# Earlier loading and combining of the gate rows and the residual input around the last two projection groups

A Trainium2 kernel in raw Bass, reviewed for correctness before it was run.

## The reference

~~~python
import jax, jax.numpy as jnp
from jax import lax
import numpy as np
D_MODEL = 1024
BATCH = 1
SEQ = 128
DEPTH = 1
DEC_BATCH = 1
DEC_SEQ = 512
PAST_LEN = 128
GRID_W = 64
D_RNN = D_MODEL
RNN_HEADS = 16
RNN_BLOCK = D_RNN // RNN_HEADS
RG_CONV_W = 4
RG_C = 8.0
D_CONV = D_MODEL
CONV_K = 31
N_EXPERTS = 16
EC_CAPACITY = 2
D_FF_E = 2 * D_MODEL
D_IN = D_RNN + 2 * D_CONV + 2 * D_MODEL
EPS = 1e-6
kernel_name = 'hybrid_rglru_conformer_ecmoe_diffusion_step'
def rmsnorm(x, g):
    xf = x.astype(jnp.float32)
    y = xf * lax.rsqrt(jnp.mean(xf * xf, axis=-1, keepdims=True) + EPS)
    return (y * g.astype(jnp.float32)).astype(x.dtype)
def layernorm(x, g, b):
    xf = x.astype(jnp.float32)
    mu = jnp.mean(xf, axis=-1, keepdims=True)
    var = jnp.mean(jnp.square(xf - mu), axis=-1, keepdims=True)
    y = (xf - mu) * lax.rsqrt(var + EPS)
    return (y * g.astype(jnp.float32) + b.astype(jnp.float32)).astype(x.dtype)
def dwconv_seq(u, w, b, pad_l, pad_r):
    C = u.shape[-1]
    y = lax.conv_general_dilated(u, w[:, None, :].astype(u.dtype), window_strides=(1,),
                                 padding=[(pad_l, pad_r)],
                                 dimension_numbers=('NWC', 'WIO', 'NWC'),
                                 feature_group_count=C)
    return y + b.astype(u.dtype)
def dwconv_grid_vertical(u, w, b):
    B, L, C = u.shape
    rows = L // GRID_W
    ug = u.reshape(B, rows, GRID_W, C)
    y = lax.conv_general_dilated(ug, w[:, None, None, :].astype(u.dtype), window_strides=(1, 1),
                                 padding=[(CONV_K // 2, CONV_K // 2), (0, 0)],
                                 dimension_numbers=('NHWC', 'HWIO', 'NHWC'),
                                 feature_group_count=C)
    return y.reshape(B, L, C) + b.astype(u.dtype)
def _lru_combine(left, right):
    a1, b1 = left
    a2, b2 = right
    return a1 * a2, a2 * b1 + b2
def rglru_direction(xc, gate_w, gate_b, lam, h0, reverse):
    B, L, R = xc.shape
    xh = xc.reshape(B, L, RNN_HEADS, RNN_BLOCK)
    gates = jnp.einsum('blhi,ghij->gblhj', xh, gate_w.astype(jnp.float32)).reshape(2, B, L, R)
    gates = gates + gate_b.astype(jnp.float32)[:, None, None, :]
    r = jax.nn.sigmoid(gates[0])
    i = jax.nn.sigmoid(gates[1])
    log_a = -RG_C * r * jax.nn.softplus(-lam.astype(jnp.float32))
    a = jnp.exp(log_a)
    bterm = jnp.sqrt(-jnp.expm1(2.0 * log_a)) * (i * xc)
    a_cum, h_zero = lax.associative_scan(_lru_combine, (a, bterm), reverse=reverse, axis=1)
    h = a_cum * h0[:, None, :] + h_zero
    h_last = h[:, 0] if reverse else h[:, -1]
    return h, h_last
def rglru_branch(xr, h0_f, h0_b, conv_w, conv_b, gate_w, gate_b, lam):
    pad_l = RG_CONV_W // 2
    xc = dwconv_seq(xr, conv_w, conv_b, pad_l, RG_CONV_W - 1 - pad_l).astype(jnp.float32)
    h_f, last_f = rglru_direction(xc, gate_w[0], gate_b[0], lam[0], h0_f.astype(jnp.float32), False)
    h_b, last_b = rglru_direction(xc, gate_w[1], gate_b[1], lam[1], h0_b.astype(jnp.float32), True)
    return (h_f + h_b).astype(xr.dtype), last_f, last_b
def conformer_branch(xv, xg, grid, dw_w, dw_b, ln_g, ln_b):
    u = xv * jax.nn.sigmoid(xg)
    if grid:
        u = dwconv_grid_vertical(u, dw_w, dw_b)
    else:
        u = dwconv_seq(u, dw_w, dw_b, CONV_K // 2, CONV_K // 2)
    return jax.nn.silu(layernorm(u, ln_g, ln_b))
def ec_moe(v, w_router, w_e1, w_e3, w_e2):
    B, n, D = v.shape
    cap = EC_CAPACITY * n // N_EXPERTS
    affin = jax.nn.softmax((v @ w_router).astype(jnp.float32), axis=-1)
    g, idx = lax.top_k(jnp.swapaxes(affin, 1, 2), cap)
    xe = jax.vmap(lambda xb, ib: xb[ib])(v, idx)
    hdn = jax.nn.silu(jnp.einsum('becd,edf->becf', xe, w_e1)) * jnp.einsum('becd,edf->becf', xe, w_e3)
    ye = jnp.einsum('becf,efd->becd', hdn, w_e2) * g[..., None].astype(v.dtype)
    out = jax.vmap(lambda ib, yb: jnp.zeros((n, D), yb.dtype).at[ib.reshape(-1)].add(yb.reshape(-1, D)))(idx, ye)
    return out
def trunk_layer(x, mod, h0_f, h0_b, grid, norm1_g, norm2_g, w_in, rnn_conv_w, rnn_conv_b,
                rnn_gate_w, rnn_gate_b, rnn_lambda, w_rnn_out, conv_dw_w, conv_dw_b,
                conv_ln_g, conv_ln_b, w_conv_out, w_out, w_router, w_e1, w_e3, w_e2):
    sh1, sc1, g1, sh2, sc2, g2 = jnp.split(mod[:, None, :].astype(x.dtype), 6, axis=-1)
    u = rmsnorm(x, norm1_g) * (1 + sc1) + sh1
    z = u @ w_in
    xr, xv, xg, ga, gb = jnp.split(z, [D_RNN, D_RNN + D_CONV, D_RNN + 2 * D_CONV,
                                      D_RNN + 2 * D_CONV + D_MODEL], axis=-1)
    y_a, last_f, last_b = rglru_branch(xr, h0_f, h0_b, rnn_conv_w, rnn_conv_b,
                                       rnn_gate_w, rnn_gate_b, rnn_lambda)
    y_b = conformer_branch(xv, xg, grid, conv_dw_w, conv_dw_b, conv_ln_g, conv_ln_b)
    merged = jax.nn.sigmoid(ga) * (y_a @ w_rnn_out) + jax.nn.sigmoid(gb) * (y_b @ w_conv_out)
    x = x + g1 * (merged @ w_out)
    v = rmsnorm(x, norm2_g) * (1 + sc2) + sh2
    x = x + g2 * ec_moe(v, w_router, w_e1, w_e3, w_e2)
    return x, last_f, last_b
def setup_inputs(seed: int = 0) -> dict:
    key = jax.random.key(seed)
    ks = jax.random.split(key, 32)
    f32 = jnp.float32
    nrm = lambda k, shape, s: jax.random.normal(k, shape, f32) * s
    u = jax.random.uniform(ks[12], (DEPTH, 2, D_RNN), f32, minval=0.9, maxval=0.999)
    a0 = u ** (1.0 / RG_C)
    lam = jnp.log(a0) - jnp.log1p(-a0)
    return {
        'x_prompt': nrm(ks[0], (BATCH, SEQ, D_MODEL), 1.0),
        'x_sample': nrm(ks[1], (DEC_BATCH, DEC_SEQ, D_MODEL), 1.0),
        'state_rglru': nrm(ks[2], (DEC_BATCH, DEPTH, 2, D_RNN), 0.5),
        'c': nrm(ks[3], (DEC_BATCH, D_MODEL), 1.0),
        'c_ctx': nrm(ks[4], (D_MODEL,), 1.0),
        'norm1_g': 1.0 + nrm(ks[5], (DEPTH, D_MODEL), 0.02),
        'norm2_g': 1.0 + nrm(ks[6], (DEPTH, D_MODEL), 0.02),
        'w_mod': nrm(ks[7], (DEPTH, D_MODEL, 6 * D_MODEL), 0.5 * D_MODEL ** -0.5),
        'b_mod': nrm(ks[8], (DEPTH, 6 * D_MODEL), 0.01),
        'w_in': nrm(ks[9], (DEPTH, D_MODEL, D_IN), D_MODEL ** -0.5),
        'rnn_conv_w': nrm(ks[10], (DEPTH, RG_CONV_W, D_RNN), RG_CONV_W ** -0.5),
        'rnn_conv_b': nrm(ks[11], (DEPTH, D_RNN), 0.01),
        'rnn_gate_w': nrm(ks[13], (DEPTH, 2, 2, RNN_HEADS, RNN_BLOCK, RNN_BLOCK), RNN_BLOCK ** -0.5),
        'rnn_gate_b': nrm(ks[14], (DEPTH, 2, 2, D_RNN), 0.01),
        'rnn_lambda': lam,
        'w_rnn_out': nrm(ks[15], (DEPTH, D_RNN, D_MODEL), D_RNN ** -0.5),
        'conv_dw_w': nrm(ks[16], (DEPTH, CONV_K, D_CONV), CONV_K ** -0.5),
        'conv_dw_b': nrm(ks[17], (DEPTH, D_CONV), 0.01),
        'conv_ln_g': 1.0 + nrm(ks[18], (DEPTH, D_CONV), 0.02),
        'conv_ln_b': nrm(ks[19], (DEPTH, D_CONV), 0.01),
        'w_conv_out': nrm(ks[20], (DEPTH, D_CONV, D_MODEL), D_CONV ** -0.5),
        'w_out': nrm(ks[21], (DEPTH, D_MODEL, D_MODEL), D_MODEL ** -0.5),
        'w_router': nrm(ks[22], (DEPTH, D_MODEL, N_EXPERTS), D_MODEL ** -0.5),
        'w_e1': nrm(ks[23], (DEPTH, N_EXPERTS, D_MODEL, D_FF_E), D_MODEL ** -0.5),
        'w_e3': nrm(ks[24], (DEPTH, N_EXPERTS, D_MODEL, D_FF_E), D_MODEL ** -0.5),
        'w_e2': nrm(ks[25], (DEPTH, N_EXPERTS, D_FF_E, D_MODEL), D_FF_E ** -0.5),
        'final_norm_g': 1.0 + nrm(ks[26], (D_MODEL,), 0.02),
    }
def reference(x_prompt, x_sample, state_rglru, c, c_ctx, norm1_g, norm2_g, w_mod, b_mod, w_in,
              rnn_conv_w, rnn_conv_b, rnn_gate_w, rnn_gate_b, rnn_lambda, w_rnn_out,
              conv_dw_w, conv_dw_b, conv_ln_g, conv_ln_b, w_conv_out, w_out, w_router,
              w_e1, w_e3, w_e2, final_norm_g):
    x = x_prompt
    bp = x.shape[0]
    zeros_h = jnp.zeros((bp, D_RNN), jnp.float32)
    ctx_states = []
    for l in range(DEPTH):
        lp = (norm1_g[l], norm2_g[l], w_in[l], rnn_conv_w[l], rnn_conv_b[l], rnn_gate_w[l],
              rnn_gate_b[l], rnn_lambda[l], w_rnn_out[l], conv_dw_w[l], conv_dw_b[l],
              conv_ln_g[l], conv_ln_b[l], w_conv_out[l], w_out[l], w_router[l],
              w_e1[l], w_e3[l], w_e2[l])
        mod_ctx = jax.nn.silu(c_ctx)[None, :] @ w_mod[l] + b_mod[l]
        x, last_f, last_b = trunk_layer(x, mod_ctx, zeros_h, zeros_h, False, *lp)
        ctx_states.append(jnp.stack([last_f, last_b], axis=1).astype(x_prompt.dtype))
    y_prompt = rmsnorm(x, final_norm_g)
    new_state_rglru = jnp.stack(ctx_states, axis=1)
    x = x_sample
    for l in range(DEPTH):
        lp = (norm1_g[l], norm2_g[l], w_in[l], rnn_conv_w[l], rnn_conv_b[l], rnn_gate_w[l],
              rnn_gate_b[l], rnn_lambda[l], w_rnn_out[l], conv_dw_w[l], conv_dw_b[l],
              conv_ln_g[l], conv_ln_b[l], w_conv_out[l], w_out[l], w_router[l],
              w_e1[l], w_e3[l], w_e2[l])
        mod = jax.nn.silu(c) @ w_mod[l] + b_mod[l]
        x, _, _ = trunk_layer(x, mod, state_rglru[:, l, 0], state_rglru[:, l, 1], True, *lp)
    y_sample = rmsnorm(x, final_norm_g)
    return (y_prompt, y_sample, new_state_rglru)
_drawn_inputs = setup_inputs
def setup_inputs(seed=0):
    import zlib
    import numpy as np
    out = dict(_drawn_inputs(seed))
    spreads = {}
    factors = {'norm1_g': 5.482,
     'norm2_g': 8.0,
     'rnn_gate_b': 8.0,
     'conv_dw_b': 8.0,
     'conv_ln_g': 8.0,
     'conv_ln_b': 8.0,
     'final_norm_g': 2.781}
    for name, (base, spread) in spreads.items():
        noise = np.random.default_rng([zlib.crc32(name.encode()), seed]).standard_normal(out[name].shape)
        drawn = base * np.exp(spread * noise) if base else spread * noise
        out[name] = __import__('jax').numpy.asarray(drawn.astype(out[name].dtype))
    for name, factor in factors.items():
        out[name] = (out[name] * factor).astype(out[name].dtype)
    return out
~~~

## The kernel before

This version passed the check below.

Parts that the change does not touch are left out, as marked.

~~~python
from contextlib import ExitStack
import concourse.bass as bass
from concourse import mybir
P = 128
D = 1024
KD = D // P
NP, NS = 128, 512
N = NP + NS
NT = N // P
HALF = N // 2
GRID_W = 64
GRID_H = NS // GRID_W
TAPS4 = 4
TAPS31 = 31
MID = TAPS31 // 2
E = 16
FF = 2 * D
KF = FF // P
CAP_P = 2 * NP // E
CAP_S = 2 * NS // E
CAP = CAP_S + CAP_P
DIN = 5 * D
EPS = 1e-6
RG_C = 8.0
S0 = NP + 3
LX = 644
LXP = LX + TAPS4
ALU = mybir.AluOpType
ACT = mybir.ActivationFunctionType
AX = mybir.AxisListType
# ... lines 31 to 34 left out
G_STATE, G_RCB, G_CDB, G_RCW, G_GB, G_LAM, G_CDW, G_NLAM = 0, 2, 3, 4, 8, 12, 14, 45
NG = 47
NCOLS = C_TAB + 8 * NG
SLOT = 4096
NSLOT = 6
WA_OFF = 0
TEMPS = 2 * SLOT
GATE_BANKS = (4, 0, 6, 2)
MOE_SLOTS = [0, 1, 2, 3, 4, 5]
# ... lines 44 to 70 left out
def trunk_layer(nc, a):
# ... lines 72 to 84 left out
    mod_rows = nc.dram_tensor("mod_rows", [4, 6 * D], F32, kind="Internal").ap()
    xn_dram = nc.dram_tensor("xn_dram", [N, D], F32, kind="Internal").ap()
    acc_dram = nc.dram_tensor("acc_dram", [N, D], F32, kind="Internal").ap()
    with ExitStack() as ctx:
        place = {}
        def sb(name, shape, dt=F32):
            place[name] = -(-nc.sbuf_base // 32) * 32
            return ctx.enter_context(nc.sbuf_tensor(name, shape, dt))
        def rounded(name, under, at, *shape):
            return nc.alloc_sbuf_tensor_at(name, [P, *shape], F32R, offset=place[under] + 4 * at)
        def sem(name):
            return ctx.enter_context(nc.semaphore(name))
# ... lines 97 to 133 left out
        ps = ctx.enter_context(nc.psum_tensor("ps", [P, 8, 512], F32))
        turned_merged = ps[:, 5:7, :].rearrange("p b c -> p (b c)")[:, 0:N]
        def flat(t):
            return t[:, :, :].rearrange("p a b -> p (a b)")
        ya_f, cu_f = flat(ya), flat(cu)
        def slot(s, n=1):
            return ring[:, s * SLOT:(s + n) * SLOT]
# ... lines 141 to 155 left out
        at = 16 * LX
        glu = temps(at, 2, N)
        cv = temps(at + 2 * N, 2, N)
        xc = temps(at + 4 * N, 2, LX)
        ln_mu = gw[:, :, :, :].rearrange("p a b c -> p (a b c)")[:, 0:N]
        ln_rs = ring[:, 2 * SLOT:2 * SLOT + N]
        at = 2 * SLOT + D
        merged = ring[:, at:at + NT * D].rearrange("p (t d) -> p t d", t=NT)
        vT = ring[:, at:at + N * KD].rearrange("p (k c) -> p k c", k=KD)
        gate_rows2 = [ring[:, at + NT * D + 512 * t:at + NT * D + 512 * (t + 1)] for t in range(NT)]
        m_hi = rounded("m_hi", "ring", at + NT * D, KD, N)
        y_hi = rounded("y_hi", "ring", at + 2 * NT * D, KD, N)
        u_hi = rounded("u_hi", "xr", 0, KD, N)
        u_lo = rounded("u_lo", "uT", 0, KD, N)
        m_lo = rounded("m_lo", "uT", 0, KD, N)
        a_lo = rounded("a_lo", "ring", WA_OFF, 3, KD, 256)
        a_hi = [rounded(f"a_hi{n}", "ring", c, KD, 256) for n, c in enumerate((6 * D, 22 * D))]
        ya_lo = rounded("ya_lo", "ya", 0, KD, N)
        yb_lo = rounded("yb_lo", "cu", 0, KD, N)
        xn2 = ring[:, at + 2 * NT * D:at + 3 * NT * D].rearrange("p (t d) -> p t d", t=NT)
        b_raw = ring[:, 2 * D:6 * D].rearrange("p (n k c) -> p n k c", n=4, k=2)
        b_lo = rounded("b_lo", "ring", 2 * D, 4, 2, 512)
        b_hi = [rounded(f"b_hi{n}", "ring", c, 2, 512) for n, c in enumerate((0, D, 6 * D, 7 * D))]
        gate_rows = [flat(sg)[:, 0:512], flat(sg)[:, 512:1024], flat(xpad)[:, 0:512], flat(xpad)[:, 512:1024], flat(vecs)]
        xn1 = cu_f.rearrange("p (t d) -> p t d", t=NT)
        mod_row = ya_f[0:4, 0:2 * D]
        mod_lo = rounded("mod_lo", "ring", 0, 4, 2, 2 * D)
        mod_hi = rounded("mod_hi", "ring", 4 * SLOT, 2, 2, 2 * D)
        g1b = cu_f[:, 0:2 * D].rearrange("p (s d) -> p s d", s=2)
        bias1 = cu_f[:, 2 * D:3 * D]
        bias2 = cu_f[:, 3 * D:4 * D]
        g1b_lo = ya_f[:, D:3 * D].rearrange("p (s d) -> p s d", s=2)
        g2b_lo = ya_f[0:CAP, 3 * D:4 * D]
        prod = cu_f[:, 4 * D:5 * D].rearrange("p (b c) -> p b c", b=2)
        g2b = ya_f[0:CAP, 0:D]
        xe = ya_f[0:CAP, D:2 * D]
        ye = ya_f[0:CAP, 2 * D:3 * D]
        xeT = ya_f[:, 3 * D:3 * D + KD * CAP].rearrange("p (k c) -> p k c", k=KD)
        xe_hi = rounded("xe_hi", "ya", 3 * D + KD * CAP, KD, CAP)
        xe_lo = rounded("xe_lo", "ya", 3 * D, KD, CAP)
        h_hi = rounded("h_hi", "cu", 3 * D, KF, CAP)
        h_lo = rounded("h_lo", "sg", 0, KF, CAP)
        w_hi = [rounded("w_hi0", "uT", 0, 4, D), rounded("w_hi1", "xr", 0, 4, D)]
        ring_lo = rounded("ring_lo", "ring", 0, NSLOT, 4, D)
        hs = cu_f[0:CAP, 0:FF]
        gf = cu_f[:, 2 * D:3 * D]
        vec_loaded = sem("vec_loaded")
        x_loaded = sem("x_loaded")
        wr_loaded = sem("wr_loaded")
        consts_ready = sem("consts_ready")
        cols_turned = sem("cols_turned")
        cols_ready = sem("cols_ready")
        c_loaded = sem("c_loaded")
        c_turned = sem("c_turned")
        silu_ready = sem("silu_ready")
        silu_split = sem("silu_split")
        exp_lam_ready = sem("exp_lam_ready")
        decay_ready = sem("decay_ready")
        mod_loaded = [sem(f"mod_loaded{s}") for s in range(8)]
        mod_hi_ready = sem("mod_hi_ready")
        mod_split = sem("mod_split")
        mod_used = sem("mod_used")
        mod_row_ready = sem("mod_row_ready")
        mod_row_stored = sem("mod_row_stored")
        mod_tiled = sem("mod_tiled")
        mod_turned = sem("mod_turned")
# ... lines 222 to 251 left out
        lru_done = sem("lru_done")
        last_turned = sem("last_turned")
        last_ready = sem("last_ready")
        state_stored = sem("state_stored")
        ln_summed = sem("ln_summed")
        ln_centred = sem("ln_centred")
        ln_squared = sem("ln_squared")
        ln_sq_used = sem("ln_sq_used")
        ln_var = sem("ln_var")
        ln_root = sem("ln_root")
        ln_scaled = sem("ln_scaled")
        a_hi_ready = sem("a_hi_ready")
        a_split = sem("a_split")
        x_reloaded = sem("x_reloaded")
        piece_loaded = [sem(f"piece_loaded{n}") for n in range(4)]
        piece_hi = sem("piece_hi")
        piece_split = sem("piece_split")
        piece_used = sem("piece_used")
        tile_done = sem("tile_done")
        gate_ready = sem("gate_ready")
        m_ready = sem("m_ready")
        y_hi_ready = sem("y_hi_ready")
        y_split = sem("y_split")
        u_hi_ready = sem("u_hi_ready")
        u_split = sem("u_split")
        yb_hi_ready = sem("yb_hi_ready")
        yb_split = sem("yb_split")
        mt_turned = sem("mt_turned")
        mt_hi_ready = sem("mt_hi_ready")
        mt_split = sem("mt_split")
        rows_loaded = sem("rows_loaded")
        rows_ready = sem("rows_ready")
        x2_ready = sem("x2_ready")
        ssq2_ready = sem("ssq2_ready")
        ms2_ready = sem("ms2_ready")
        root2_ready = sem("root2_ready")
        r2_ready = sem("r2_ready")
        xn2_ready = sem("xn2_ready")
        rows_stored = sem("rows_stored")
        vt_turned = sem("vt_turned")
        vt_dve = sem("vt_dve")
        vt_act = sem("vt_act")
        logit_done = sem("logit_done")
        lg_ready = sem("lg_ready")
        lg_turned = sem("lg_turned")
        max_ready = sem("max_ready")
        exp_ready = sem("exp_ready")
        soft_ready = sem("soft_ready")
        soft_turned = sem("soft_turned")
        top_ready = sem("top_ready")
        top_turned = sem("top_turned")
        idx_ready = sem("idx_ready")
        w_loaded = [sem(f"w_loaded{s}") for s in range(NSLOT)]
        unit_hi = sem("unit_hi")
        unit_split = sem("unit_split")
        unit_used = sem("unit_used")
        xe_modulated = sem("xe_modulated")
        xe_hi_ready = sem("xe_hi_ready")
        h_hi_ready = sem("h_hi_ready")
        xe_loaded = sem("xe_loaded")
        xe_turned = sem("xe_turned")
# ... lines 313 to 332 left out
        GROUPS = [(w_in, 3 * D), (w_in, 3 * D + 512), (w_ro, 0), (w_ro, 512),
                  (w_in, 4 * D), (w_co, 0), (w_in, 4 * D + 512), (w_co, 512), (w_out, 0), (w_out, 512)]
        GATES, MERGES = (0, 1, 4, 6), (2, 3, 5, 7)
        BANKS = [0, 1, 2, 3, 4, 7]
        def piece_done(eng, q):
            if q % 4 == 3:
                eng.wait_ge(tile_done, NT * (q // 4 + 1))
            else:
                eng.wait_ge(piece_used, 3 * (q // 4) + q % 4 + 1)
        def tile_bank(n):
# ... lines 343 to 357 left out
        def _(eng):
# ... lines 359 to 370 left out
                        eng.dma_start(gw[64 * half:64 * half + 64, t, :, 64 * half:64 * half + 64],
                                      gate_w[:, :, bass.ds(i * 4 + (2 * t + half), 1), :].rearrange("i g h j -> i g (h j)"))\
                            .then_inc(gw_loaded, 16)
            for n in range(4):
                load_mod(n)
            for t in range(NT):
                eng.dma_start(xr[:, t, :], x_prompt if t == 0 else x_sample[t - 1]).then_inc(x_loaded, 16)
            eng.dma_start(wr[:, :, :], w_router).then_inc(wr_loaded, 16)
            for n in range(4, 12):
                load_mod(n)
            eng.wait_ge(mod_used, 2 * 9 + 2)
            for kind in range(3):
                load_a(0, kind)
            eng.wait_ge(consts_ready, 4)
            load_gates(0)
            with eng.Fori(0, 3) as i:
                for kind, done in enumerate((xr_done, xv_done, xg_done)):
                    eng.wait_ge(done, i * 2 + 2)
                    load_a(i + 1, kind)
                eng.wait_ge(gate_done, i * 8 + 8)
                load_gates(i + 1)
            def load_piece(q):
                w, c = GROUPS[q // 4]
                eng.dma_start(b_raw[:, q % 4, :, :], w[:, 2 * (q % 4):2 * (q % 4) + 2, c:c + 512]).then_inc(piece_loaded[q % 4], 16)
            for q in range(36):
                if q < 4:
                    eng.wait_ge(xg_done if q >= 2 else xv_done, 8)
                else:
                    piece_done(eng, q - 4)
                load_piece(q)
                if q == 12:
                    eng.wait_ge(last_ready, 1)
                    eng.dma_start(a["new_state"][0, 0].rearrange("s (k p) -> (s k) p", p=P), last_t[:, :]).then_inc(state_stored, 16)
            eng.wait_ge(tile_done, NT * 8)
            eng.wait_ge(mod_row_stored, 16 * 3)
            for g, first in ((g1b, 0), (g1b_lo, 2)):
                for s in range(2):
                    eng.dma_start(g[:, s, :], mod_rows[first + s:first + s + 1, 2 * D:3 * D].broadcast_to([P, D]))\
                        .then_inc(rows_loaded, 16)
            eng.dma_start(bias1, a["b_mod"][0:1, 2 * D:3 * D].broadcast_to([P, D])).then_inc(rows_loaded, 16)
            eng.dma_start(bias2, a["b_mod"][0:1, 5 * D:6 * D].broadcast_to([P, D])).then_inc(rows_loaded, 16)
            for g, first in ((g2b, 0), (g2b_lo, 2)):
                for s, lo, hi in ((1, 0, CAP_S), (0, CAP_S, CAP)):
                    eng.dma_start(g[lo:hi, :], mod_rows[first + s:first + s + 1, 5 * D:6 * D].broadcast_to([hi - lo, D]))\
                        .then_inc(rows_loaded, 16)
            def load_chunk(e, m):
                eng.dma_start(chunk(m), chunk_source(e, m)).then_inc(w_loaded[MOE_SLOTS[m % NSLOT]], 16)
            for q in range(36, 40):
                piece_done(eng, q - 4)
                load_piece(q)
                if q == 36:
                    for t in range(NT):
                        eng.dma_start(xr[:, t, :], x_prompt if t == 0 else x_sample[t - 1]).then_inc(x_reloaded, 16)
            eng.wait_ge(tile_done, NT * 10)
            load_chunk(0, 0)
            load_chunk(0, 1)
            eng.wait_ge(logit_done, NT)
            load_chunk(0, 2)
            load_chunk(0, 3)
            eng.wait_ge(vt_turned, NT)
            eng.wait_ge(rows_stored, 16 * 2 * NT)
            load_chunk(0, 4)
            load_chunk(0, 5)
            eng.dma_start(gf, a["final_norm_g"].rearrange("(o d) -> o d", o=1).broadcast_to([P, D])).then_inc(gf_loaded, 16)
            with eng.Fori(0, E - 1) as i:
                for n in range(12):
                    m = (n + NSLOT) % 12
                    e = i + (n + NSLOT) // 12
                    if m < 8:
                        w = (w_e1, w_e3)[m // 2 % 2][bass.ds(e, 1), :, :, :].rearrange("e p k f -> p (e k) f")
                        src = w[:, 4 * (m % 2):4 * (m % 2) + 4, (m // 4) * D:(m // 4 + 1) * D]
                    else:
                        src = w_e2_rows[:, bass.ds(e * 4 + (m - 8), 1), :, :].rearrange("p q k f -> p (q k) f")
                    product_done(eng, i, n)
                    eng.dma_start(chunk(m), src).then_inc(w_loaded[MOE_SLOTS[m % NSLOT]], 16)
            for m in range(NSLOT, 12):
                product_done(eng, E - 1, m - NSLOT)
                load_chunk(E - 1, m)
            eng.wait_ge(scattered, 16 * E)
            for t in range(NT):
                eng.dma_start(xr[:, t, :], acc_dram[P * t:P * t + P, :]).then_inc(fin_loaded[t], 16)
            for t in range(NT):
                eng.wait_ge(out_ready, t + 1)
                eng.dma_start(a["y_prompt"][0] if t == 0 else a["y_sample"][0].rearrange("(t p) d -> t p d", p=P)[t - 1],
                              xr[:, t, :]).then_inc(out_stored, 16)
            eng.wait_ge(out_stored, 16 * NT)
            eng.wait_ge(state_stored, 16)
        @block.gpsimd
        def _(eng):
# ... lines 460 to 471 left out
            def rows_of(v):
                return v.rearrange("(r p) -> r p", p=P)
            vec_in(C_BMOD, 0, rows_of(a["b_mod"][0]))
            vec_in(C_N1, 0, rows_of(a["norm1_g"][0]))
            vec_in(C_N2, 0, rows_of(a["norm2_g"][0]))
# ... lines 477 to 487 left out
            for i in range(3):
                eng.wait_ge(mod_row_ready, i + 1)
                eng.dma_start(mod_rows[:, i * (2 * D):(i + 1) * (2 * D)], mod_row).then_inc(mod_row_stored, 16)
            with eng.Fori(0, 4) as i:
                for n in range(4):
# ... lines 493 to 509 left out
            with eng.Fori(0, E) as i:
# ... lines 511 to 516 left out
                eng.indirect_dma_start(out=acc_dram, out_offset=bass.IndirectOffsetOnAxis(ap=idx_s[:, 0:1], axis=0),
                                       in_=ye, in_offset=None, compute_op=ALU.add).then_inc(scattered, 16)
                step.restart()
                eng.wait_ge(scattered, i * 16 + 16)
        @block.scalar
        def _(eng):
# ... lines 523 to 537 left out
            def mod_sums(i):
                eng.wait_ge(mod_used, 8 * i + 8)
                if i:
                    eng.wait_ge(mod_row_stored, 16 * i)
                    eng.wait_ge(mod_turned, i)
                b = 4 * (i % 2)
# ... lines 544 to 549 left out
            for t in range(NT):
                if t:
                    eng.wait_ge(ssq_ready, t)
                eng.activation(xn1[:, t, :], xr[:, t, :], ACT.Square, accum_out=rstat[:, 0, t:t + 1]).then_inc(ssq_ready, 1)
            eng.wait_ge(ms_ready, 1)
            eng.activation(rstat[:, 2, :], rstat[:, 1, :], ACT.Sqrt).then_inc(root_ready, 1)
# ... lines 556 to 558 left out
            for t in range(NT):
                eng.activation(xn1[:, t, :], xr[:, t, :], ACT.Copy, scale=rstat[:, 3, t:t + 1]).then_inc(xn1_ready, 1)
            mod_high(6)
            def ut_part(k):
# ... lines 563 to 584 left out
            eng.wait_ge(consts_ready, 4)
            def a_high(i, kind, first=False):
                eng.wait_ge(wa_loaded[kind], i * 16 + 16)
                if kind == 2:
# ... lines 589 to 600 left out
            def piece_high(q):
                eng.wait_ge(piece_loaded[q % 4], 16 * (q // 4 + 1))
                if q < 4:
                    eng.wait_ge(xr_done if q < 2 else xg_done, 8)
                else:
                    piece_done(eng, q - 4)
                eng.activation(b_hi[q % 4][:, :, :], b_raw[:, q % 4, :, :], ACT.Copy).then_inc(piece_hi, 1)
            def gates_of(g):
                n = GATES.index(g)
                for t in range(NT):
                    eng.wait_ge(tile_done, NT * g + t + 1)
                    if n >= 2:
                        eng.wait_ge(m_ready, NT * (0, 2)[n - 2] + t + 1)
# ... lines 614 to 703 left out
            for g in range(3, 7):
                if g == 4:
                    eng.wait_ge(tile_done, NT * 4)
                    yb_high(0, 4)
                piece_high(4 * g + 4)
# ... lines 709 to 729 left out
            def norm_rows(t):
                eng.wait_ge(x2_ready, NT + t + 1)
                if t:
                    eng.wait_ge(xn2_ready, t)
                eng.activation(xn2[:, t, :], xr[:, t, :], ACT.Square, accum_out=rstat[:, 0, t:t + 1]).then_inc(ssq2_ready, 1)
                eng.wait_ge(ms2_ready, t + 1)
                eng.activation(rstat[:, 2, t:t + 1], rstat[:, 1, t:t + 1], ACT.Sqrt).then_inc(root2_ready, 1)
                eng.wait_ge(r2_ready, t + 1)
                eng.activation(xn2[:, t, :], xr[:, t, :], ACT.Copy, scale=rstat[:, 3, t:t + 1]).then_inc(xn2_ready, 1)
                eng.wait_ge(xn2_ready, t + 1)
                eng.dma_start(xn_dram[P * t:P * t + P, :], xn2[:, t, :]).then_inc(rows_stored, 16)
                eng.dma_start(acc_dram[P * t:P * t + P, :], xr[:, t, :]).then_inc(rows_stored, 16)
            def modulate_half(t):
                eng.wait_ge(vt_turned, t + 1)
# ... lines 744 to 799 left out
            for t in range(NT + 1):
                if t < NT:
                    eng.wait_ge(fin_loaded[t], 16)
                    if t >= 2:
                        eng.wait_ge(fin_ssq, t - 1)
                    eng.activation(xn1[:, t % 2, :], xr[:, t, :], ACT.Square, accum_out=rstat[:, 0, t:t + 1]).then_inc(fin_ssq, 1)
                if t:
                    eng.wait_ge(fin_ms, t)
                    eng.activation(rstat[:, 2, t - 1:t], rstat[:, 1, t - 1:t], ACT.Sqrt).then_inc(fin_root, 1)
        @block.vector
        def _(eng):
            step = Steps(eng, dve_step)
            def inverse_root(ssq_sem, n, ms_sem, root_sem, t0, t1):
                eng.wait_ge(ssq_sem, n)
                eng.tensor_scalar(rstat[:, 1, t0:t1], rstat[:, 0, t0:t1], 1.0 / D, EPS, ALU.mult, ALU.add).then_inc(ms_sem, 1)
            def mod_low(n):
                for half in range(2):
# ... lines 817 to 828 left out
            def modulated(dst, v, c):
                eng.wait_ge(modc_ready, 1 if v == 1 else 3)
                for s in range(2):
                    ins = eng.scalar_tensor_tensor(out=dst[:, :, s], in0=modc[:, v * KD:v * KD + KD, s], scalar=1.0,
                                                   in1=cols[:, c:c + KD], op0=ALU.add, op1=ALU.mult)
                ins.then_inc(a12_ready, 1)
                eng.wait_ge(a12_ready, 1 if v == 1 else 2)
            eng.wait_ge(silu_ready, 1)
            eng.tensor_tensor(silu_parts[:, :, 2:4].rearrange("p k s -> p s k"), silu_c[:, :, 0:2].rearrange("p k s -> p s k"),
# ... lines 838 to 890 left out
            eng.wait_ge(decay_ready, 1)
            eng.wait_ge(mod_row_stored, 48)
            table = cols[:, C_TAB:NCOLS].rearrange("p (g c) -> p g c", c=KD)
            ranges = conv_ranges()
            step.restart()
            def a_low(i, kind):
                eng.wait_ge(a_hi_ready, i * 3 + (kind + 1))
                eng.tensor_tensor(a_lo[:, kind, :, :], wa(kind), a_hi[kind % 2][:, :, :].bitcast(F32), ALU.subtract)\
                    .then_inc(a_split, 1)
            def piece_low(q):
                eng.wait_ge(piece_hi, q + 1)
                eng.tensor_tensor(b_lo[:, q % 4, :, :], b_raw[:, q % 4, :, :], b_hi[q % 4][:, :, :].bitcast(F32), ALU.subtract)\
# ... lines 903 to 911 left out
            def dve_channels(i, final):
                eng.tensor_copy(cur[:, :, :], table[:, :, bass.ds(i * 2, 2)]).then_inc(cur_ready, 1)
                eng.wait_ge(cur_ready, i + 1)
                for k in range(1, TAPS4):
                    for t in range(2):
                        if k == 1:
                            eng.wait_ge(tap0_ready, i * 2 + (t + 1))
                        else:
                            step.wait(0 if k == TAPS4 - 1 and t == 1 else 1)
                        ins = eng.scalar_tensor_tensor(out=xc[:, t, :], in0=xpad[:, t, k:k + LX], scalar=cur[:, G_RCW + k, t:t + 1],
                                                       in1=xc[:, t, :], op0=ALU.mult, op1=ALU.add)
# ... lines 923 to 939 left out
                for n, (k, lo, hi, s) in enumerate(ranges):
                    if n == len(ranges) // 2:
                        next_low(i, final, 1, (2, 3))
                    for t in range(2):
                        eng.wait_ge(dve_step, behind[t, lo < NP])
                        ins = eng.scalar_tensor_tensor(out=cv[:, t, lo:hi], in0=glu[:, t, lo + s:hi + s],
                                                       scalar=cur[:, G_CDW + k, t:t + 1], in1=cv[:, t, lo:hi],
# ... lines 947 to 953 left out
                for n in range(4):
                    t, d = n // 2, n % 2
                    eng.wait_ge(decay_sq, i * 4 + (n + 1))
                    eng.scalar_tensor_tensor(out=lr_q[:, t, d, :], in0=lr_q[:, t, d, :], scalar=1.0, in1=lr_r[:, t, d, :],
                                             op0=ALU.add, op1=ALU.mult).then_inc(in_sq, 1)
                for n in range(4):
                    t, d = n // 2, n % 2
# ... lines 961 to 976 left out
                for t in range(2):
                    for lo, to, n in ((0, 0, NP), (S0, NP, NS)):
                        step.did(eng.tensor_tensor(ya[:, bass.ds(i * 2 + t, 1), to:to + n].rearrange("p a c -> p (a c)"),
                                                   lr_r[:, t, 0, lo:lo + n], lr_r[:, t, 1, lo:lo + n], ALU.add))
                step.did(eng.tensor_copy(last[:, 0, bass.ds(i * 2, 2)], lr_r[:, :, 0, NP - 1]))
                eng.wait_ge(cv_copied, i * 2 + 2)
# ... lines 983 to 990 left out
            def centre(k0, k1):
                for k in range(k0, k1):
                    eng.tensor_tensor(cu[:, k, :], cu[:, k, :], ln_mu, ALU.add).then_inc(ln_centred, 1)
            def yb_low(k0, k1):
                for k in range(k0, k1):
                    eng.wait_ge(yb_hi_ready, k + 1)
                    eng.tensor_tensor(yb_lo[:, k, :], cu[:, k, :], y_hi[:, k, :].bitcast(F32), ALU.subtract).then_inc(yb_split, 1)
            def merge_tiles(g):
                order = MERGES.index(g)
                rows = gate_rows2 if g == 3 else gate_rows
                for t in range(NT):
                    n = NT * g + t
                    eng.wait_ge(tile_done, n + 1)
                    eng.wait_ge(gate_ready, NT * order + t + 1)
                    m = merged[:, t, 512 * (order % 2):512 * (order % 2) + 512]
                    if g < 4:
                        eng.tensor_tensor(m, rows[t], ps[:, tile_bank(n), :], ALU.mult).then_inc(m_ready, 1)
                    else:
                        step.did(eng.tensor_tensor(rows[t], rows[t], ps[:, tile_bank(n), :], ALU.mult))
                        step.wait()
                        eng.tensor_tensor(m, m, rows[t], ALU.add).then_inc(m_ready, 1)
            piece_low(7)
            for h in range(2):
                eng.wait_ge(y_hi_ready, h + 1)
                eng.tensor_tensor(ya_lo[:, 4 * h:4 * h + 4, :], ya[:, 4 * h:4 * h + 4, :], y_hi[:, 4 * h:4 * h + 4, :].bitcast(F32),
                                  ALU.subtract).then_inc(y_split, 1)
            piece_low(8)
            piece_low(9)
            eng.wait_ge(last_turned, 1)
            eng.tensor_copy(last_t[:, :], ps[0:16, 7, 0:P]).then_inc(last_ready, 1)
# ... lines 1021 to 1023 left out
            centre(0, 4)
            piece_low(10)
            centre(4, 8)
            for q in range(11, 14):
                piece_low(q)
            eng.wait_ge(ln_sq_used, KD)
            eng.tensor_scalar(ln_rs.rearrange("p (h c) -> p h c", h=2), ps[:, 5:7, 0:HALF], 1.0 / D, EPS, ALU.mult, ALU.add)\
                .then_inc(ln_var, 1)
            merge_tiles(2)
            piece_low(14)
            piece_low(15)
            eng.wait_ge(ln_root, 1)
            step.did(eng.reciprocal(ln_rs, ln_rs))
            eng.wait_ge(ln_centred, KD)
            for g in range(3, 7):
                if g == 4:
                    yb_low(0, 4)
                piece_low(4 * g + 4)
                if g == 3:
                    step.wait()
                    for k in range(KD):
                        eng.tensor_tensor(cu[:, k, :], cu[:, k, :], ln_rs, ALU.mult).then_inc(ln_scaled, 1)
                if g == 4:
                    yb_low(4, 8)
                piece_low(4 * g + 5)
                if g in MERGES:
                    merge_tiles(g)
                piece_low(4 * g + 6)
                piece_low(4 * g + 7)
            def merged_low(k):
                eng.wait_ge(mt_hi_ready, k + 1)
                eng.tensor_tensor(m_lo[:, k, :], turned_merged, m_hi[:, k, :].bitcast(F32), ALU.subtract).then_inc(mt_split, 1)
            for k in range(4):
                merged_low(k)
                if k == 2:
                    merge_tiles(7)
                piece_low(32 + k)
            merged_low(4)
            piece_low(36)
            merged_low(5)
            merged_low(6)
            piece_low(37)
            merged_low(7)
            piece_low(38)
            eng.wait_ge(rows_loaded, 16 * 10)
            step.did(eng.tensor_tensor(g1b, g1b, g1b_lo, ALU.add))
            step.did(eng.tensor_tensor(g2b, g2b, g2b_lo, ALU.add))
            step.wait()
            for s in range(2):
                step.did(eng.tensor_tensor(g1b[:, s, :], g1b[:, s, :], bias1, ALU.add))
            eng.tensor_tensor(g2b, g2b, bias2[0:CAP, :], ALU.add).then_inc(rows_ready, 1)
            step.wait()
            def residual(h, t):
                n = NT * (8 + h) + t
                eng.wait_ge(tile_done, n + 1)
                b = 5 + t % 2 if h else tile_bank(n)
                x = xr[:, t, 512 * h:512 * h + 512]
                step.did(eng.tensor_tensor(prod[:, t % 2, :], ps[:, b, :], g1b[:, min(t, 1), 512 * h:512 * h + 512], ALU.mult))
                step.wait()
                eng.tensor_tensor(x, x, prod[:, t % 2, :], ALU.add).then_inc(x2_ready, 1)
            def modulate_half(t):
                eng.wait_ge(vt_turned, t + 1)
                for k in range(4):
                    ins = eng.tensor_scalar(vT[:, k, P * t:P * t + P], ps[:, 2 * (t % 2), P * k:P * k + P],
                                            a2[:, k, min(t, 1):min(t, 1) + 1], modc[:, 24 + k, min(t, 1):min(t, 1) + 1],
                                            ALU.mult, ALU.add)
                ins.then_inc(vt_dve, 1)
            def logits(t):
                eng.wait_ge(logit_done, t + 1)
                eng.tensor_copy(lg[:, P * t:P * t + P], ps[0:E, 4, P * (t % 4):P * (t % 4) + P]).then_inc(lg_ready, 1)
            eng.wait_ge(x_reloaded, 16 * NT)
            for t in range(NT):
                residual(0, t)
            piece_low(39)
            for t in range(NT):
                residual(1, t)
                inverse_root(ssq2_ready, t + 1, ms2_ready, root2_ready, t, t + 1)
                eng.wait_ge(root2_ready, t + 1)
                eng.reciprocal(rstat[:, 3, t:t + 1], rstat[:, 2, t:t + 1]).then_inc(r2_ready, 1)
                if t:
                    modulate_half(t - 1)
                if t >= 2:
                    logits(t - 2)
            modulate_half(NT - 1)
            logits(NT - 2)
            logits(NT - 1)
            eng.wait_ge(lg_turned, 1)
            step.did(eng.tensor_reduce(sstat[:, 2, :], ps[:, 5, 0:16 * NT].rearrange("p (t e) -> p t e", e=E), AX.X, ALU.max))
            step.wait()
            eng.tensor_scalar(sstat[:, 0, :], sstat[:, 2, :], -1.0, None, ALU.mult).then_inc(max_ready, 1)
            eng.wait_ge(exp_ready, NT)
            step.did(eng.reciprocal(sstat[:, 2, :], sstat[:, 1, :]))
            step.wait()
            for t in range(NT):
                eng.tensor_scalar(soft[:, t, :], soft[:, t, :], sstat[:, 2, t:t + 1], None, ALU.mult).then_inc(soft_ready, 1)
            eng.wait_ge(soft_turned, NT)
            step.did(eng.tensor_copy(lg[:, 0:NP], ps[0:E, 6, 0:NP]))
            step.did(eng.tensor_copy(lg[:, NP:N], ps[0:E, 7, :]))
            step.wait()
            for rows, first, rounds in ((lg[:, NP:N], 0, CAP_S // 8), (lg[:, 0:NP], CAP_S, CAP_P // 8)):
                for r in range(rounds):
                    best = gates_e[:, first + 8 * r:first + 8 * r + 8]
                    step.did(eng.max(best, rows))
                    step.wait()
                    step.did(eng.max_index(idx[:, first + 8 * r:first + 8 * r + 8], best, rows))
                    if r < rounds - 1:
                        step.wait()
                        step.did(eng.match_replace(rows, best, rows, -1.0))
                        step.wait()
            step.wait()
            step.did(eng.tensor_scalar(idx_f[:, 0:CAP_S], idx[:, 0:CAP_S], float(NP), None, ALU.add))
            eng.tensor_copy(idx_f[:, CAP_S:CAP], idx[:, CAP_S:CAP]).then_inc(top_ready, 1)
            eng.wait_ge(top_turned, 1)
            eng.tensor_copy(idx_t[:, 0:E], ps[0:CAP, 0, 0:E]).then_inc(idx_ready, 1)
            eng.tensor_copy(idx_t[:, E:E + 1], ps[0:CAP, 0, E - 1:E]).then_inc(idx_ready, 1)
            eng.tensor_copy(gate_t[:, :], ps[0:CAP, 0, E:2 * E]).then_inc(idx_ready, 1)
            eng.wait_ge(idx_ready, 3)
            eng.wait_ge(rows_ready, 1)
            def modulate_xe():
                for k in range(KD):
                    b, c = 6 + k // 4, CAP * (k % 4)
                    for s, lo, hi in ((1, 0, CAP_S), (0, CAP_S, CAP)):
                        ins = eng.tensor_scalar(xeT[:, k, lo:hi], ps[:, b, c + lo:c + hi], a2[:, k, s:s + 1],
                                                modc[:, 24 + k, s:s + 1], ALU.mult, ALU.add)
                ins.then_inc(xe_modulated, 1)
            def split_piece(i, m):
# ... lines 1150 to 1165 left out
            def split_h(i, half):
                eng.wait_ge(h_hi_ready, i * 2 + (half + 1))
                hi, lo = (x[:, 8 * half:8 * half + 8, :].rearrange("p (b k) c -> p b (k c)", b=2) for x in (h_hi, h_lo))
                eng.tensor_tensor(lo, ps[:, 6:8, 0:4 * CAP], hi.bitcast(F32), ALU.subtract).then_inc(hT_ready, 1)
            def output(i):
                product_done(eng, i, 11)
                gate = gate_t[:, E - 1:E] if type(i) is int else gate_t[:, bass.ds(i, 1)]
                eng.scalar_tensor_tensor(out=ye.rearrange("c (b f) -> c b f", b=2), in0=ps[0:CAP, 4:6, :], scalar=gate,
                                         in1=g2b.rearrange("c (b f) -> c b f", b=2), op0=ALU.mult, op1=ALU.mult)\
                    .then_inc(ye_ready, 1)
            def dve_expert(i, final):
# ... lines 1177 to 1209 left out
        def _(eng):
# ... lines 1211 to 1303 left out
            def products(g, p, x_hi, x_lo):
                q = 4 * g + p
                eng.wait_ge(piece_split, q + 1)
                for t in range(NT):
# ... lines 1308 to 1315 left out
                    if p == 3:
                        ins.then_inc(tile_done, 1)
                if p < 3:
                    ins.then_inc(piece_used, 1)
            def turn_merged(k):
                eng.wait_ge(m_ready, NT * (3 if k < 4 else 4))
                if k:
                    eng.wait_ge(mt_split, k)
# ... lines 1324 to 1359 left out
            for k in range(KD):
# ... lines 1361 to 1363 left out
                for t in range(NT):
# ... lines 1365 to 1370 left out
                    if k == KD - 1:
                        ins.then_inc(tile_done, 1)
                if k in (1, 3, 5):
                    ins.then_inc(piece_used, 1)
                if 1 <= k <= 4:
                    turn_merged(k + 3)
            def last_products(t):
                if t >= 2:
                    eng.wait_ge(x2_ready, NT + t - 1)
                for k in range(KD):
                    if t == 0 and k % 2 == 0:
                        eng.wait_ge(piece_split, 37 + k // 2)
                    for n, (x, w) in enumerate(((m_hi, b_hi[k // 2][:, k % 2, :]), (m_hi, b_lo[:, k // 2, k % 2, :]),
                                                (m_lo, b_hi[k // 2][:, k % 2, :]))):
                        ins = eng.matmul(ps[:, 5 + t % 2, :], x[:, k, P * t:P * t + P], w,
                                         start=k == 0 and n == 0, stop=k == KD - 1 and n == 2)
                ins.then_inc(tile_done, 1)
            def turn_normed(t):
                eng.wait_ge(xn2_ready, t + 1)
# ... lines 1390 to 1443 left out
            with eng.Fori(0, E) as i:
                eng.wait_ge(xeT_ready, i + 1)
                def rows_times(m, bank, x_hi, x_lo, k0, first, last_one):
                    eng.wait_ge(unit_split, units(i, m))
                    for kk in range(4):
# ... lines 1449 to 1476 left out
_INS = ["x_prompt", "x_sample", "state_rglru", "c", "c_ctx", "norm1_g", "norm2_g", "w_mod", "b_mod", "w_in",
        "rnn_conv_w", "rnn_conv_b", "rnn_gate_w", "rnn_gate_b", "rnn_lambda", "w_rnn_out", "conv_dw_w", "conv_dw_b",
        "conv_ln_g", "conv_ln_b", "w_conv_out", "w_out", "w_router", "w_e1", "w_e3", "w_e2", "final_norm_g"]
_OUTS = [("y_prompt", (1, NP, D)), ("y_sample", (1, NS, D)), ("new_state", (1, 1, 2, D))]
def kernel(**inputs):
# ... lines 1482 to 1486 left out
    for name in _INS:
        x = np.ascontiguousarray(inputs[name])
        arrays[f"in_{name}"] = x
        args[name] = nc.dram_tensor(f"in_{name}", x.shape, mybir.dt.from_np(x.dtype), kind="ExternalInput").ap()
    for name, shape in _OUTS:
        args[name] = nc.dram_tensor(f"out_{name}", shape, F32, kind="ExternalOutput").ap()
# ... lines 1493 to 1496 left out
~~~

## The change

The change takes row loads and the reload of `xr` off the stretch between the merge and the output projection. The expert-gate rows, their bias and the low half of the first gate are fetched into the dead `ya` buffer at piece 20, under a new semaphore `slot_rows_loaded`. `xr` is reloaded tile by tile during pieces 32 to 35, and of the row loads only `g1b` and `bias1` remain to be fetched after group 7. The vector engine finishes `g2b` early, between the merged splits, and `piece_low(38)` and `piece_low(39)` are placed around the remaining row work.

~~~diff
--- before.py
+++ after.py
@@ -182,9 +182,9 @@
         mod_lo = rounded("mod_lo", "ring", 0, 4, 2, 2 * D)
         mod_hi = rounded("mod_hi", "ring", 4 * SLOT, 2, 2, 2 * D)
         g1b = cu_f[:, 0:2 * D].rearrange("p (s d) -> p s d", s=2)
         bias1 = cu_f[:, 2 * D:3 * D]
-        bias2 = cu_f[:, 3 * D:4 * D]
+        bias2 = ya_f[0:CAP, 4 * D:5 * D]
         g1b_lo = ya_f[:, D:3 * D].rearrange("p (s d) -> p s d", s=2)
         g2b_lo = ya_f[0:CAP, 3 * D:4 * D]
         prod = cu_f[:, 4 * D:5 * D].rearrange("p (b c) -> p b c", b=2)
         g2b = ya_f[0:CAP, 0:D]
@@ -278,8 +278,9 @@
         yb_split = sem("yb_split")
         mt_turned = sem("mt_turned")
         mt_hi_ready = sem("mt_hi_ready")
         mt_split = sem("mt_split")
+        slot_rows_loaded = sem("slot_rows_loaded")
         rows_loaded = sem("rows_loaded")
         rows_ready = sem("rows_ready")
         x2_ready = sem("x2_ready")
         ssq2_ready = sem("ssq2_ready")
@@ -397,31 +398,33 @@
                     eng.wait_ge(xg_done if q >= 2 else xv_done, 8)
                 else:
                     piece_done(eng, q - 4)
                 load_piece(q)
+                if q == 20:
+                    eng.wait_ge(mod_row_stored, 16 * 3)
+                    for s in range(2):
+                        eng.dma_start(g1b_lo[:, s, :], mod_rows[2 + s:3 + s, 2 * D:3 * D].broadcast_to([P, D]))\
+                            .then_inc(slot_rows_loaded, 16)
+                    for g, first in ((g2b, 0), (g2b_lo, 2)):
+                        for s, lo, hi in ((1, 0, CAP_S), (0, CAP_S, CAP)):
+                            eng.dma_start(g[lo:hi, :], mod_rows[first + s:first + s + 1, 5 * D:6 * D].broadcast_to([hi - lo, D]))\
+                                .then_inc(slot_rows_loaded, 16)
+                    eng.dma_start(bias2, a["b_mod"][0:1, 5 * D:6 * D].broadcast_to([CAP, D])).then_inc(slot_rows_loaded, 16)
+                for t in {32: (0,), 33: (1,), 34: (2,), 35: (3, 4)}.get(q, ()):
+                    eng.dma_start(xr[:, t, :], x_prompt if t == 0 else x_sample[t - 1]).then_inc(x_reloaded, 16)
                 if q == 12:
                     eng.wait_ge(last_ready, 1)
                     eng.dma_start(a["new_state"][0, 0].rearrange("s (k p) -> (s k) p", p=P), last_t[:, :]).then_inc(state_stored, 16)
-            eng.wait_ge(tile_done, NT * 8)
-            eng.wait_ge(mod_row_stored, 16 * 3)
-            for g, first in ((g1b, 0), (g1b_lo, 2)):
-                for s in range(2):
-                    eng.dma_start(g[:, s, :], mod_rows[first + s:first + s + 1, 2 * D:3 * D].broadcast_to([P, D]))\
-                        .then_inc(rows_loaded, 16)
+            piece_done(eng, 32)
+            load_piece(36)
+            for part in range(2):
+                eng.dma_start(g1b[:, part, :], mod_rows[part:part + 1, 2 * D:3 * D].broadcast_to([P, D])).then_inc(rows_loaded, 16)
             eng.dma_start(bias1, a["b_mod"][0:1, 2 * D:3 * D].broadcast_to([P, D])).then_inc(rows_loaded, 16)
-            eng.dma_start(bias2, a["b_mod"][0:1, 5 * D:6 * D].broadcast_to([P, D])).then_inc(rows_loaded, 16)
-            for g, first in ((g2b, 0), (g2b_lo, 2)):
-                for s, lo, hi in ((1, 0, CAP_S), (0, CAP_S, CAP)):
-                    eng.dma_start(g[lo:hi, :], mod_rows[first + s:first + s + 1, 5 * D:6 * D].broadcast_to([hi - lo, D]))\
-                        .then_inc(rows_loaded, 16)
             def load_chunk(e, m):
                 eng.dma_start(chunk(m), chunk_source(e, m)).then_inc(w_loaded[MOE_SLOTS[m % NSLOT]], 16)
-            for q in range(36, 40):
+            for q in range(37, 40):
                 piece_done(eng, q - 4)
                 load_piece(q)
-                if q == 36:
-                    for t in range(NT):
-                        eng.dma_start(xr[:, t, :], x_prompt if t == 0 else x_sample[t - 1]).then_inc(x_reloaded, 16)
             eng.wait_ge(tile_done, NT * 10)
             load_chunk(0, 0)
             load_chunk(0, 1)
             eng.wait_ge(logit_done, NT)
@@ -1057,23 +1060,25 @@
                 merged_low(k)
                 if k == 2:
                     merge_tiles(7)
                 piece_low(32 + k)
+                if k == 0:
+                    eng.wait_ge(slot_rows_loaded, 16 * 7)
+                    step.did(eng.tensor_tensor(g2b, g2b, g2b_lo, ALU.add))
+                    step.wait()
+                    eng.tensor_tensor(g2b, g2b, bias2, ALU.add).then_inc(rows_ready, 1)
             merged_low(4)
             piece_low(36)
             merged_low(5)
             merged_low(6)
             piece_low(37)
             merged_low(7)
-            piece_low(38)
-            eng.wait_ge(rows_loaded, 16 * 10)
+            eng.wait_ge(rows_loaded, 16 * 3)
             step.did(eng.tensor_tensor(g1b, g1b, g1b_lo, ALU.add))
-            step.did(eng.tensor_tensor(g2b, g2b, g2b_lo, ALU.add))
             step.wait()
             for s in range(2):
                 step.did(eng.tensor_tensor(g1b[:, s, :], g1b[:, s, :], bias1, ALU.add))
-            eng.tensor_tensor(g2b, g2b, bias2[0:CAP, :], ALU.add).then_inc(rows_ready, 1)
-            step.wait()
+            piece_low(38)
             def residual(h, t):
                 n = NT * (8 + h) + t
                 eng.wait_ge(tile_done, n + 1)
                 b = 5 + t % 2 if h else tile_bank(n)
@@ -1091,11 +1096,13 @@
             def logits(t):
                 eng.wait_ge(logit_done, t + 1)
                 eng.tensor_copy(lg[:, P * t:P * t + P], ps[0:E, 4, P * (t % 4):P * (t % 4) + P]).then_inc(lg_ready, 1)
             eng.wait_ge(x_reloaded, 16 * NT)
+            step.wait()
             for t in range(NT):
+                if t == 3:
+                    piece_low(39)
                 residual(0, t)
-            piece_low(39)
             for t in range(NT):
                 residual(1, t)
                 inverse_root(ssq2_ready, t + 1, ms2_ready, root2_ready, t, t + 1)
                 eng.wait_ge(root2_ready, t + 1)
~~~

## The check

The check is the build for the chip, then a run in the instruction-level simulator with its race detector on. The run must end, and the outputs must be finite and agree with the reference within bounds. The ways it can end:

A. it passes
B. a data race: two accesses to the same memory (SBUF, PSUM or DRAM) that nothing orders, a PSUM bank conflict among them
C. a semaphore race: a wait that different increments can meet, or an increment or clear that is not ordered with a wait and can change what the wait sees
D. deadlock or hang: instructions wait on each other for ever, whether the build finds the cycle, the simulator stops, or the run times out
E. NaN or inf turns up in an output or on the way
F. wrong values: finite, but they differ from the reference by more than the check allows
G. a read of memory that was never written or still holds another tile's data, or an access out of bounds
H. the build refuses the kernel: no space, an operand or instruction that the hardware rules do not allow, or a check of the builder such as low-precision accumulation
I. the chip stops the program with an error

## The review, before the run

**Early writes into `ya` (q == 20).** This is the riskiest move, because `ya_lo` covers all 5120 columns of `ya` and groups 2 and 3 (`w_ro`) read it.
- Before these loads SP has passed `piece_done(eng, 16)`, which is `piece_used >= 3*4+0+1 = 13`. That is the end of piece 0 of group 4.
- Matmuls complete in program order, so groups 0 to 3 have finished reading.
- The vector and scalar reads of `ya` feed `ya_lo` and `y_hi`, so they precede those matmuls.
- `mod_rows` is guarded by `wait_ge(mod_row_stored, 16 * 3)`, and the same wait covers the stores that read the `mod_row` alias in `ya`.

**Layout inside `ya`.** `g2b` is 0:D, `g1b_lo` is D:3D, `g2b_lo` is 3D:4D and the new `bias2` is 4D:5D, so all are disjoint.
- Later, `xe_hi` covers columns 3712 to 4352 and overlaps `bias2` from 4096.
- `bias2` is last read by the add that increments `rows_ready`. The vector engine waits for `rows_ready` before `modulate_xe`, whose `xe_modulated` must come before the `xe_hi` split.
- `xe` and `ye` overlap `g1b_lo`. It is consumed before `residual`, long before the indices exist.

**`xr` reload.** `u_hi` lies over `xr` and is last read by group 6, the last `w_in` group.
- The first reload, at q == 32, follows `piece_done(28)`, which is `piece_used >= 22`. That is piece 0 of group 7, so group 6 is done.
- Five loads add 80, and the wait is `16 * NT = 80`.

**`g1b` and `bias1` in `cu`.** `yb_lo` covers `cu` until group 7 ends.
- The explicit `tile_done, NT * 8` wait is gone. However, q == 35 already waits `piece_done(31)`, which is `tile_done >= 40`, and `piece_done(32)` asks for `piece_used >= 25`, in group 8.

**Counts.** `slot_rows_loaded` receives 2 + 4 + 1 = 7 loads against `16 * 7`. `rows_loaded` receives 2 + 1 = 3 against `16 * 3`. Both waits take the full total, so no partial completion can meet them.

**Deadlock.**
- The vector wait at k == 0 depends only on SP at piece 20.
- The `rows_loaded` wait depends on SP passing `piece_used >= 25`, which is group 8 at k = 1. That needs the early merged splits and `piece_low(32)`, all earlier in vector order.
- `piece_low(38)` now follows that wait. Neither group 8 nor the row loads depend on it.
- `piece_low(39)` now stands before `residual(0, 3)`. It needs `piece_hi` 40, hence `tile_done >= 45`.
- Group 8 accumulates its five tiles with k outside t and signals all of them at k = 7. It therefore needs no residual to finish.
- Pieces 36 to 39 are still split in ascending order, so the `piece_split` thresholds keep their meaning.

**An earlier `piece_split` 40.** The tensor engine may start `last_products(0)` while residuals 3 and 4 still read PSUM.
- Those products write banks 5 and 6. `BANKS = [0, 1, 2, 3, 4, 7]` holds the group 8 tiles.
- `turn_normed` waits on `xn2_ready`, which follows `x2_ready >= 6`, so all five first-half residuals precede it.

**Same-engine hazards on the vector engine.**
- `g2b` has `did`, then `wait`, then the bias add, whose `rows_ready` is waited on before use.
- `g1b` has a wait between its two additions. The new `step.wait()` before the residual loop covers the bias additions.
- The `prod` double buffer is used as before.

**Shapes and numerics.** `bias2` is `[CAP, D]` and is broadcast to `[CAP, D]`. Row indices `2 + s` and `part` match the old ones. Sums keep their order. Operands start at partition 0.

**Least trusted place.** This is the early reuse of `ya` together with the omitted lines. A hidden scratch use of `ya` after group 3, or a scalar-engine wait on `x2_ready` before `piece_high(39)`, would break the argument. The declared aliases show no such scratch use. The old schedule shows only that `piece_high(39)` needed at most five residuals. One more semaphore is a small build risk.

Chances: A 90%, B 4%, C 1%, D 2%, E 0.5%, F 1%, G 0.5%, H 0.7%, I 0.3%.

Forecast: A

## The result

The version failed with a data race.

~~~text
RaceCondition: Single-core race (core 0)
WRITE(cu) without proper synchronization with prior op READ(cu) which is DVE instruction #689, but this WRITE is only synchronized with DVE instructions through #688.
Prior Instruction I-2382 : DVE TensorTensor wait:S[dve_step]>=21 out=[dt.float32@xr_set+4096:[[5120, 128], [1, 512]]] in=[dt.float32@xr_set+4096:[[5120, 128], [1, 512]], dt.float32@cu_set+4096:[[5120, 128], [1, 512]]] op=AluOpType.add  update:S[x2_ready]++1
Current Instruction I-2384 : DVE TensorTensor wait:S[tile_done]>=46 out=[dt.float32@cu_set+4096:[[5120, 128], [1, 512]]] in=[dt.float32@ps_set+2560:[[4096, 128], [1, 512]], dt.float32@cu_set+512:[[5120, 128], [1, 512]]] op=AluOpType.mult  update:S[dve_step]++1
~~~

## The repair

A later version passed the same check. Against the failing version:

~~~diff
--- before.py
+++ after.py
@@ -1077,21 +1077,21 @@
             step.wait()
             for s in range(2):
                 step.did(eng.tensor_tensor(g1b[:, s, :], g1b[:, s, :], bias1, ALU.add))
             piece_low(38)
             def residual(h, t):
                 n = NT * (8 + h) + t
                 eng.wait_ge(tile_done, n + 1)
                 b = 5 + t % 2 if h else tile_bank(n)
                 x = xr[:, t, 512 * h:512 * h + 512]
-                step.did(eng.tensor_tensor(prod[:, t % 2, :], ps[:, b, :], g1b[:, min(t, 1), 512 * h:512 * h + 512], ALU.mult))
+                step.did(eng.tensor_tensor(prod[:, n % 2, :], ps[:, b, :], g1b[:, min(t, 1), 512 * h:512 * h + 512], ALU.mult))
                 step.wait()
-                eng.tensor_tensor(x, x, prod[:, t % 2, :], ALU.add).then_inc(x2_ready, 1)
+                eng.tensor_tensor(x, x, prod[:, n % 2, :], ALU.add).then_inc(x2_ready, 1)
             def modulate_half(t):
                 eng.wait_ge(vt_turned, t + 1)
                 for k in range(4):
                     ins = eng.tensor_scalar(vT[:, k, P * t:P * t + P], ps[:, 2 * (t % 2), P * k:P * k + P],
                                             a2[:, k, min(t, 1):min(t, 1) + 1], modc[:, 24 + k, min(t, 1):min(t, 1) + 1],
                                             ALU.mult, ALU.add)
                 ins.then_inc(vt_dve, 1)
             def logits(t):
                 eng.wait_ge(logit_done, t + 1)
~~~

## Why

The fault is a write-after-read on the `prod` scratch at the seam between the two halves of the residual loop.

**Decoding the message.**
- The current instruction waits `S[tile_done]>=46`. In `residual`, `n = NT * (8 + h) + t` with the wait at `n + 1`. So n = 45, which is h = 1 and t = 0.
- It reads `ps_set+2560`, which is bank 5 (`5 + t % 2`), and `cu_set+512`, which is `g1b[:, 0, 512:1024]`. It writes `cu_set+4096`, which is `prod[:, 0, :]` (`prod` starts at 4 * D).
- The prior instruction updates `xr_set+4096`, which is tile t = 4 with h = 0. It reads `cu_set+4096`, which is `prod[:, 4 % 2, :]`, the same half.

So the add of `residual(0, 4)` reads the buffer that the multiply of `residual(1, 0)` overwrites.

**Why nothing orders them.** Inside one half, `t % 2` alternates. The write of trip t reuses the buffer read by the add of trip t - 2. Between them lies the `step.wait()` of trip t - 1, which waits for a multiply that comes after that add, so the reuse is covered.

NT is 5, so t = 4 and the next half's t = 0 are both even and use the same buffer in consecutive calls. The last `step.wait()` is the one in `residual(0, 4)`. It covers that call's multiply (#688) but not its add (#689), which is exactly what the tool reports.

**Why the older version passed.** `piece_low(39)` stood between the two halves. `last_products(0)` waits on `piece_split` at `37 + k // 2`, reaching 40 at k = 6, before its `tile_done` increment. That increment is the one that makes 46. So the wait on 46 implied that `piece_low(39)` had finished, and with it, in vector order, the add before it.

The change calls `piece_low(39)` at `if t == 3:`, before `residual(0, 3)`. The same wait on 46 now proves only that vector work up to that point is done, before #688. The added `step.wait()` stands ahead of the loop and cannot cover the seam.

**The repair.** Both changed lines index `prod` by `n % 2`. Here n runs 40 to 49 without a break, so `residual(0, 4)` uses half 0 and `residual(1, 0)` uses half 1. Half 1 was last read by the add of `residual(0, 3)`, which precedes #688 and so is covered by the existing wait. At every later trip the alternation again puts a waited multiply between reader and writer. This cures the race, because the two consecutive calls no longer share a half, and it adds no wait. The repair has no other lines.

The early loads into `ya`, the `xr` reload, the new semaphore and the early `g2b` sums are unchanged between the failing and passing versions. They have nothing to do with the fault.

Putting `piece_low(39)` back after the first loop, or waiting on `x2_ready` before the second, should also order the pair; not run. The `then_inc` of `piece_low` is left out. One increment per piece is inferred from `eng.wait_ge(piece_split, q + 1)`.

## On a chip

Not settled by anything shown. The Trainium skill's page "VectorE: DVE Perf Modes" measures a read after a write between two unsynchronised vector instructions coming back stale, but this pair is a write after a read, which it does not measure. If the multiply's write did overtake the add's read, up to half a row tile of `xr` would be wrong, and nothing shown here would raise an error.

## The review in hindsight

The step that went wrong is "The `prod` double buffer is used as before." The index expression was unchanged, but the ordering it leaned on was not checked.

The review had already noted that `piece_split` 40 now arrives early and that the tensor engine may start `last_products(0)` while residuals 3 and 4 run. It followed that loosening only into the PSUM banks and into `turn_normed`. The same loosening weakens what `eng.wait_ge(tile_done, n + 1)` proves to the vector engine itself.

Writing out the sequence of `prod` halves would have shown it: 0 1 0 1 0 for h = 0, then 0 1 0 1 0 for h = 1. With NT = 5 the same half comes twice in a row at the seam. There the diff removes `piece_low(39)`, the only call between the halves. The last `step.wait()` precedes the add of `residual(0, 4)`, and the wait on 46 no longer covers it, so no line orders that add before the next multiply.

The failing run reported only this race. The lines behind the other closures, on the counts, the `ya` and `xr` reuse and the deadlock, are unchanged in the version that passed.

## What to carry to other kernels

When an instruction that signals another engine is moved earlier, redo every later wait that depends on that signal, including waits back on the same engine. Each such wait may now prove less.

For a two-deep scratch indexed by a loop counter, write out the indices across the seam of consecutive loops. An odd trip count with a restarted counter uses one half twice in a row, and a running counter avoids that. Program order on the vector engine did not satisfy the race detector for a write after a read.
